# Reordered FF2 product groups with a second operand reload, earlier row statistics and gating, and shifted closing points in the FF1 phase

A Trainium2 kernel in raw Bass, reviewed for correctness before it was run.

## The reference

~~~python
import jax, jax.numpy as jnp
from jax import lax
import numpy as np
D_MODEL = 2048
BATCH = 1
SEQ = 512
DEPTH = 1
D_MIX = D_MODEL
D_LRU = D_MIX // 2
N_LRU_BLOCKS = 16
LRU_BLOCK = D_LRU // N_LRU_BLOCKS
CONV_WIDTH = 4
LRU_C = 8.0
D_ATT = D_MIX - D_LRU
ATT_HEAD_DIM = 128
N_ATT_HEADS = D_ATT // ATT_HEAD_DIM
Q_BLOCK = 128
D_FF = 4 * D_MODEL
N_MOD = 6
EPS = 1e-6
D_IN_PROJ = 2 * D_LRU + 3 * D_ATT + N_ATT_HEADS
kernel_name = "hymba_rglru_fox_sandwich_adaln"
def rms_norm(x, g):
    xf = x.astype(jnp.float32)
    y = xf * lax.rsqrt(jnp.mean(jnp.square(xf), axis=-1, keepdims=True) + EPS)
    return (y * g.astype(jnp.float32)).astype(x.dtype)
def modulate(h, shift, scale):
    return h * (1 + scale[:, None, :]) + shift[:, None, :]
def causal_depthwise_conv(u, w, b):
    C = u.shape[-1]
    out = lax.conv_general_dilated(
        u, w[:, None, :], window_strides=(1,), padding=[(CONV_WIDTH - 1, 0)],
        dimension_numbers=("NWC", "WIO", "NWC"), feature_group_count=C)
    return out + b
def rg_lru(xc, w_rg, b_rg, w_ig, b_ig, lam):
    B, S, C = xc.shape
    xb = xc.reshape(B, S, N_LRU_BLOCKS, LRU_BLOCK)
    r = jax.nn.sigmoid(jnp.einsum("bsni,nij->bsnj", xb, w_rg).reshape(B, S, C) + b_rg)
    i = jax.nn.sigmoid(jnp.einsum("bsni,nij->bsnj", xb, w_ig).reshape(B, S, C) + b_ig)
    log_a = -LRU_C * r.astype(jnp.float32) * jax.nn.softplus(-lam.astype(jnp.float32))
    a = jnp.exp(log_a)
    mult = jnp.sqrt(-jnp.expm1(2.0 * log_a))
    bx = mult * (i * xc).astype(jnp.float32)
    def combine(left, right):
        a1, b1 = left
        a2, b2 = right
        return a1 * a2, a2 * b1 + b2
    _, h = lax.associative_scan(combine, (a, bx), axis=1)
    return h.astype(xc.dtype)
def fox_attention(q, k, v, log_f):
    B, S, H, Dh = q.shape
    n_blocks = S // Q_BLOCK
    F = jnp.cumsum(log_f, axis=1).transpose(0, 2, 1)
    qb = q.reshape(B, n_blocks, Q_BLOCK, H, Dh).transpose(1, 0, 2, 3, 4)
    Fq = F.reshape(B, H, n_blocks, Q_BLOCK).transpose(2, 0, 1, 3)
    key_pos = jnp.arange(S)
    scale = Dh ** -0.5
    def attend_block(args):
        qi, Fi, blk = args
        s = jnp.einsum("bqhd,bkhd->bhqk", qi, k, preferred_element_type=jnp.float32) * scale
        bias = Fi[..., :, None] - F[..., None, :]
        q_pos = blk * Q_BLOCK + jnp.arange(Q_BLOCK)
        causal = key_pos[None, :] <= q_pos[:, None]
        logits = jnp.where(causal, s + bias, -jnp.inf)
        p = jax.nn.softmax(logits, axis=-1)
        return jnp.einsum("bhqk,bkhd->bqhd", p.astype(v.dtype), v)
    out = lax.map(attend_block, (qb, Fq, jnp.arange(n_blocks)))
    return out.transpose(1, 0, 2, 3, 4).reshape(B, S, H, Dh)
def setup_inputs(seed: int = 0) -> dict:
    key = jax.random.key(seed)
    ks = jax.random.split(key, 24)
    L, D = DEPTH, D_MODEL
    nrm = jax.random.normal
    def gain(k, n):
        return 1.0 + 0.05 * nrm(k, (L, n), jnp.float32)
    a0 = jax.random.uniform(ks[12], (L, D_LRU), jnp.float32, minval=0.9, maxval=0.999)
    return {
        "x": nrm(ks[0], (BATCH, SEQ, D), jnp.float32),
        "c": nrm(ks[1], (BATCH, D), jnp.float32),
        "w_ada": 0.5 * nrm(ks[2], (L, D, N_MOD * D), jnp.float32) * D ** -0.5,
        "b_ada": 0.01 * nrm(ks[3], (L, N_MOD * D), jnp.float32),
        "g_pre_mix": gain(ks[4], D),
        "g_post_mix": gain(ks[5], D),
        "g_pre_mlp": gain(ks[6], D),
        "g_post_mlp": gain(ks[7], D),
        "w_in": nrm(ks[8], (L, D, D_IN_PROJ), jnp.float32) * D ** -0.5,
        "conv_w": nrm(ks[9], (L, CONV_WIDTH, D_LRU), jnp.float32) * CONV_WIDTH ** -0.5,
        "conv_b": 0.01 * nrm(ks[10], (L, D_LRU), jnp.float32),
        "w_rg": nrm(ks[11], (L, N_LRU_BLOCKS, LRU_BLOCK, LRU_BLOCK), jnp.float32) * LRU_BLOCK ** -0.5,
        "b_rg": 0.01 * nrm(ks[13], (L, D_LRU), jnp.float32),
        "w_ig": nrm(ks[14], (L, N_LRU_BLOCKS, LRU_BLOCK, LRU_BLOCK), jnp.float32) * LRU_BLOCK ** -0.5,
        "b_ig": 0.01 * nrm(ks[15], (L, D_LRU), jnp.float32),
        "lru_lambda": jnp.log(a0) - jnp.log1p(-a0),
        "b_forget": jax.random.uniform(ks[16], (L, N_ATT_HEADS), jnp.float32, minval=1.0, maxval=4.0),
        "g_lru_out": gain(ks[17], D_LRU),
        "g_att_out": gain(ks[18], D_ATT),
        "w_out": nrm(ks[19], (L, D_MIX, D), jnp.float32) * D_MIX ** -0.5,
        "w_ff1": nrm(ks[20], (L, D, D_FF), jnp.float32) * D ** -0.5,
        "w_ff2": nrm(ks[21], (L, D_FF, D), jnp.float32) * D_FF ** -0.5,
    }
def reference(x, c, w_ada, b_ada, g_pre_mix, g_post_mix, g_pre_mlp, g_post_mlp, w_in, conv_w, conv_b,
              w_rg, b_rg, w_ig, b_ig, lru_lambda, b_forget, g_lru_out, g_att_out, w_out, w_ff1, w_ff2):
    B, S, _ = x.shape
    c_act = jax.nn.silu(c)
    split_at = [D_LRU, 2 * D_LRU, 2 * D_LRU + D_ATT, 2 * D_LRU + 2 * D_ATT, 2 * D_LRU + 3 * D_ATT]
    for l in range(DEPTH):
        mod = c_act @ w_ada[l] + b_ada[l]
        sh1, sc1, gt1, sh2, sc2, gt2 = jnp.split(mod, N_MOD, axis=-1)
        h = modulate(rms_norm(x, g_pre_mix[l]), sh1, sc1)
        proj = h @ w_in[l]
        u_lru, u_gate, q, k, v, f_logit = jnp.split(proj, split_at, axis=-1)
        xc = causal_depthwise_conv(u_lru, conv_w[l], conv_b[l])
        y_lru = rg_lru(xc, w_rg[l], b_rg[l], w_ig[l], b_ig[l], lru_lambda[l]) * jax.nn.gelu(u_gate)
        q = q.reshape(B, S, N_ATT_HEADS, ATT_HEAD_DIM)
        k = k.reshape(B, S, N_ATT_HEADS, ATT_HEAD_DIM)
        v = v.reshape(B, S, N_ATT_HEADS, ATT_HEAD_DIM)
        log_f = jax.nn.log_sigmoid((f_logit + b_forget[l]).astype(jnp.float32))
        y_att = fox_attention(q, k, v, log_f).reshape(B, S, D_ATT)
        y = jnp.concatenate([rms_norm(y_lru, g_lru_out[l]), rms_norm(y_att, g_att_out[l])], axis=-1) @ w_out[l]
        x = x + gt1[:, None, :] * rms_norm(y, g_post_mix[l])
        h = modulate(rms_norm(x, g_pre_mlp[l]), sh2, sc2)
        y = jnp.square(jax.nn.relu(h @ w_ff1[l])) @ w_ff2[l]
        x = x + gt2[:, None, :] * rms_norm(y, g_post_mlp[l])
    return x
_drawn_inputs = setup_inputs
def setup_inputs(seed=0):
    import zlib
    import numpy as np
    out = dict(_drawn_inputs(seed))
    spreads = {}
    factors = {'b_ada': 3.546,
     'g_pre_mix': 3.179,
     'g_post_mix': 3.594,
     'g_pre_mlp': 3.634,
     'g_post_mlp': 3.89,
     'conv_b': 8.0,
     'b_rg': 57.955,
     'b_ig': 48.554,
     'g_lru_out': 5.506,
     'g_att_out': 5.555}
    for name, (base, spread) in spreads.items():
        noise = np.random.default_rng([zlib.crc32(name.encode()), seed]).standard_normal(out[name].shape)
        drawn = base * np.exp(spread * noise) if base else spread * noise
        out[name] = __import__('jax').numpy.asarray(drawn.astype(out[name].dtype))
    for name, factor in factors.items():
        out[name] = (out[name] * factor).astype(out[name].dtype)
    return out
~~~

## The kernel before

This version passed the check below.

Parts that the change does not touch are left out, as marked.

~~~python
from contextlib import ExitStack
import concourse.bass as bass
from concourse import mybir
F32 = mybir.dt.float32
F32R = mybir.dt.float32r
ALU = mybir.AluOpType
ACT = mybir.ActivationFunctionType
AX = mybir.AxisListType.X
P = 128
EPS = 1e-6
LRU_C = 8.0
MASKED = -1e30
RING = 4
COLS = 512
LAG = 3
TAKE_LAG = 2
def hybrid_layer(nc, x, c, w_ada, b_ada, g_pre_mix, g_post_mix, g_pre_mlp, g_post_mlp, w_in, conv_w, conv_b,
                 w_rg, b_rg, w_ig, b_ig, lru_lambda, b_forget, g_lru_out, g_att_out, w_out, w_ff1, w_ff2, out):
    S, D = x.shape[1], x.shape[2]
    D_LRU, D_ATT, D_FF = conv_b.shape[1], g_att_out.shape[1], w_ff1.shape[2]
    HEADS = b_forget.shape[1]
    DH = D_ATT // HEADS
    CW = conv_w.shape[1]
    LB = w_rg.shape[2]
    KT = D // P
    NT = S // P
    CT = D_LRU // P
    CHUNKS = 16
    FF = D_FF // CHUNKS
    FT = FF // P
# ... lines 31 to 34 left out
    PASSES = [(4, 0, 2), (5, 2, 4), (None, 4, 8)]
    FIRST_UNITS, P_UNIT, Q_UNIT, BACK_UNIT = [], {}, {}, {}
# ... lines 37 to 46 left out
    DONE_PAIRS = {gi: j1 for gi, _, j1 in PASSES if gi is not None}
    V_FROM = [DONE_PAIRS.get(gi, 0) for gi in range(8)]
    START = [8 * gi - sum(V_FROM[:gi]) for gi in range(9)]
    U_LAST = len(FIRST_UNITS)
    U_PROJ = U_LAST + 2
    U_ATT = U_PROJ + START[8]
    U_OUT = U_ATT + HEADS
    U_MLP = U_OUT + 24
    REST = [(2, 0), (0, 1), (1, 1), (2, 1), (3, 0), (3, 1)]
    def ada_after(n):
        u = n - U_OUT
        e = n - U_PROJ
        return (e >= 0) - (14 <= e < 16) + (6 <= e < 14 or 22 <= e < 26 or 29 <= e < 45) + (3 <= u < 18 and u % 4 != 2)
    stream, main_pos, ada_pos, ada_of = [], {}, {}, {}
    def put_units(n):
# ... lines 62 to 77 left out
    POS_MLP = len(stream)
    assert len(ada_pos) == 16 * 8
    CONV = 16
    BLOCKS = D_FF // 256
    FIRST = 4
    U_A = U_MLP + CONV
    U_B = U_A + 7 * (BLOCKS - FIRST)
    GROUPS = 16
    U_END = U_B + 14 * GROUPS
    G_LAST = U_END - 14
    for n in range(U_MLP, U_A):
        main_pos[n] = len(stream)
        ada_of[n] = []
        stream.append(("w", n))
    P1, P5, P6, P3, P7, P2, P4 = range(7)
    OPERAND = {P1: 0, P5: 3, P6: 4, P3: 5, P7: 6, P2: 2, P4: 1}
    KINDS = [(P1, P5, P6, P3, P7, P2, P4)] * (GROUPS - 1) + [(P1, P2, P5, P6, P3, P7, P4)]
    X_PRODUCTS = (P1, P6, P7, P4)
    SUM_INDEX = {P5: 0, P6: 1, P7: 2, P4: 3}
    CLOSE_AT = {b: {4: 8, 5: 15, BLOCKS - 1: 7 * (BLOCKS - 4) + 3}.get(b, 7 * (b - 3)) for b in range(3, BLOCKS)}
    def a_unit(n):
        return divmod(n - U_A, 7)
    def b_unit(n):
        g, s = divmod(n - U_B, 14)
        return g, KINDS[g][s // 2], s % 2
    def sum_count(n):
        if n < U_B:
            blk, pos = a_unit(n)
            return 4 * blk + pos
        g, kind, h = b_unit(n)
        return 4 * (BLOCKS - FIRST) + 8 * g + 2 * SUM_INDEX[kind] + h + 1
    def made_of_sums(n):
        if n >= U_END:
# ... lines 111 to 114 left out
    def reads_before(m):
        return m + (m > 7 * GROUPS - 2)
    SUMS_AT = {14: 0, 20: 1, 26: 2, 28: 3, 30: 4, 34: 5, 39: 6, 43: 7, 51: 8, 57: 9}
    SUMS_IN = {0: 3, 1: 7, 2: 2, 3: 3, 4: 1, 5: 7, 6: 1, 7: 3, 8: 5, 9: 7}
    ADA_COL = [base * D + g * COLS for base in (4, 2, 3, 5) for g in range(4)]
    COLUMNS = {cg: i for i, cg in enumerate((0, 1, 2, 3, 8, 9, 10, 11))}
    ROWS = {cg: i for i, cg in enumerate((4, 5, 6, 7, 12, 13, 14, 15))}
    ACC_AT = {m: (m - 6) % 3 if 8 <= m < 12 else m % 2 for m in range(24)}
    PE_ROWS = {0: (10, 11, 14, 15)}
    DVE_ROWS = [[k for k in range(16) if k not in PE_ROWS.get(j, ())] for j in range(8)]
    def dve_rows(j, k=0):
        return sum(len(rows) for rows in DVE_ROWS[:j]) + (sum(row < k for row in DVE_ROWS[j]) if k else 0)
    def pe_rows(j, k):
        return sum((i, row) < (j, k) for i, rows in PE_ROWS.items() for row in rows)
    READ_BY = {m: max([i + 1 for i in range(m) if ACC_AT[i] == ACC_AT[m]], default=0) for m in range(24)}
    def width(n):
# ... lines 131 to 137 left out
    with ExitStack() as ctx:
        def sb(name, shape, dt=F32):
            return ctx.enter_context(nc.sbuf_tensor(name, shape, dt))
        def sem(name):
            return ctx.enter_context(nc.semaphore(name))
        def overlay(*specs):
            with ExitStack() as phase:
                return [phase.enter_context(nc.sbuf_tensor(n, s, d)) for n, s, d in specs]
# ... lines 146 to 165 left out
        G_PRE_MIX, G_PRE_MLP, CONVW, CONVB, B_RG, B_IG, LAMBDA, G_LRU, G_ATT = 0, 16, 32, 64, 72, 80, 88, 96, 104
# ... lines 167 to 193 left out
        w2_tiles, = overlay(("w2_tiles", [P, 2, 2, 2 * COLS], F32))
        _, y2 = overlay(("pad11", [P, 32 * 256], F32), ("y2", [P, NT, D], F32))
        _, op, G2 = overlay(("pad12", [P, 80 * 256], F32), ("op", [P, 7, 2, 4, 256], F32R), ("G2", [P, D], F32))
        _, x1r_a, _, x1r_b, _, x1r_c, gated = overlay(
# ... lines 198 to 211 left out
        def h_sum_of(kt):
            return x_tok[:, kt // 4, kt % 4 * COLS:(kt % 4 + 1) * COLS]
        def tile_cols(row, part):
            return row.rearrange("p (s r c) -> p s r c", s=2, r=2)[:, :, part, :]
        def h_part(kt, part):
# ... lines 217 to 230 left out
        def b_source(n):
            g, kind, h = b_unit(n)
            return {P1: b_tile[0], P3: b_tile[2], P2: b_tile[3], P7: b_tile[1]}.get(kind, b_sum)[:, h, :]
        def tile_count(kappa):
            return 16 * (kappa // 3 + 1)
# ... lines 236 to 242 left out
        def pairs_of(g, kind):
            p = g % 2
            if kind in X_PRODUCTS:
                return pairs[0] if (g, kind) == (GROUPS - 1, P4) else pairs[2 * p]
            return pairs[2 * (1 - p) + 1] if kind == P2 else pairs[2 * p + 1]
        def a_bank(blk, pos):
            return banks[4 * (blk % 2) + {P3: 1, P5: 1, P2: 2}.get(pos, 0)][:, 0:256]
        def y_cols(t, side, r):
            return slice(side * (D // 2) + r * COLS, side * (D // 2) + (r + 1) * COLS)
        with ExitStack() as whole:
            banks = [whole.enter_context(nc.psum_tensor(f"bank{b}", [P, COLS], F32)) for b in range(8)]
        pairs = [ctx.enter_context(nc.psum_tensor(f"pair{b}", [P, 2, COLS], F32)) for b in range(4)]
        SET_P, SET_Q = banks[:4], banks[4:]
        f_scr = nc.dram_tensor("f_scratch", [HEADS, S], F32, kind="Internal").ap()
        k_scr = nc.dram_tensor("k_scratch", [2 * 4, P, S], F32, kind="Internal").ap()
        x1_scr = nc.dram_tensor("x1_scratch", [S, D], F32, kind="Internal").ap()
        gate_scr = nc.dram_tensor("gate_scratch", [2, D], F32, kind="Internal").ap()
        u_scr = nc.dram_tensor("u_scratch", [8, P, 7, 2, 4, 256], F32, kind="Internal").ap()
# ... lines 261 to 309 left out
        w2_in = sem("w2_in")
        op_in = [sem(f"op_in{i}") for i in range(7)]
        u_stored = [sem(f"u_stored{i}") for i in range(2)]
        w1_first_lo, first_half = sem("w1_first_lo"), sem("first_half")
        t_sum, t_ready = sem("t_sum"), sem("t_ready")
        w_sum, c_copied, c_added, y_read = (sem(n) for n in ("w_sum", "c_copied", "c_added", "y_read"))
        relu_done, u_done, u_sum, op_hi_ready, op_lo_ready = (
            sem(n) for n in ("relu_done", "u_done", "u_sum", "op_hi_ready", "op_lo_ready"))
# ... lines 318 to 321 left out
        TURNED = [(0, 0), (0, 1), (0, 2), (0, 3), (1, 0), (1, 1), (1, 2), (2, 0), (2, 1), (2, 2), (2, 3), (3, 0),
                  (3, 1), (3, 2), (1, 3), (3, 3)]
        BY_ACT = [(0, 0), (0, 1), (0, 2), (0, 3), (2, 0), (2, 1), (2, 2), (3, 1), (3, 2), (1, 3), (3, 3)]
        BY_DVE = [(1, 0), (3, 0), (2, 3), (1, 1), (1, 2)]
        def turn_bank(t, g):
            if t % 2 == 0:
                return SET_P[g]
            return {(1, 3): SET_Q[1], (3, 3): SET_Q[0]}.get((t, g), SET_Q[g])
        def turned_wait(engine, t, g):
            if (t, g) in BY_ACT:
# ... lines 332 to 339 left out
        SCORE_AT = {3: (banks[4], 0), 2: (banks[5], 0), 0: (banks[5], 3 * P), 1: (banks[6], 0)}
        LP_AT = [0, P, 3 * P, 6 * P]
        PT_PSUM = {0: (banks[4], 0), 1: (banks[5], 0), 3: (banks[5], 3 * P), 2: (banks[6], 0)}
        PT_AT = {0: 0, 1: 4 * P, 3: 7 * P, 2: 8 * P}
        @block.sync
        def _(sp):
# ... lines 346 to 356 left out
            def source(n):
# ... lines 358 to 369 left out
                if n < U_OUT:
                    g, v = divmod(n - U_ATT, 4)
                    return rows(w_out2, v * 2 * P, g * COLS)
                if n < U_MLP:
                    r, v = divmod(n - U_OUT, 4)
                    g, half = REST[r]
                    return rows(w_out2, half * D_LRU + v * 2 * P, g * COLS)
                chunk, j = divmod(n - U_MLP, 8)
                if chunk == 0:
                    return rows(w_ff12, j * 2 * P, 0)
                return rows(w_ff12, j % 4 * 4 * P, (2 + j // 4) * 256, 4, 256)
            def load_tile(kappa):
                blk, par = divmod(kappa, 2)
                cols = slice((FIRST + blk) * 256, (FIRST + blk + 1) * 256)
                sp.dma_start(k_tile[kappa % 3], w_ff12[:, cols].rearrange("(j e p) n -> e p j n", e=2, p=P)[par]
                             ).then_inc(tile_in[kappa % 3], 16)
            def load_w2(g, which):
                K, r = divmod(g, 2)
                half, side = ((0, 0), (0, 1), (1, 1), (1, 0))[which]
                c0 = side * (D // 2) + r * COLS
                src = w_ff22[K * 1024:(K + 1) * 1024, c0:c0 + COLS].rearrange("(b e p) n -> e p b n", e=2, p=P)[half]
                sp.dma_start(b_tile[which].rearrange("p h (b n) -> p (h b) n", n=COLS), src
                             ).then_inc((tile_in[2], w2_in, tile_in[0], tile_in[1])[which], 16)
            def load_operand(K, kind):
                f = OPERAND[kind]
                sp.dma_start(op[:, f].rearrange("p a b n -> p (a b n)").bitcast(F32), u_scr[K, :, f].rearrange("p a b n -> p (a b n)")
                             ).then_inc(op_in[kind], 16)
            def load_init(m):
                if m > 8:
                    sp.wait_ge(acc_first, m - 8)
# ... lines 400 to 404 left out
            def load(pos):
# ... lines 406 to 410 left out
                if kind == "ada":
                    cg, r = divmod(n, 8)
                    src = w_ada2[:, ADA_COL[cg]:ADA_COL[cg] + COLS].rearrange("(p k) n -> p k n", p=P)[:, 2 * r:2 * r + 2]
                else:
# ... lines 415 to 418 left out
            def start_quarter(j, q):
# ... lines 420 to 422 left out
                if i >= 4:
                    sp.wait_ge(row_added, dve_rows(j - 1, 4 * q + 4))
                    if any(k // 4 == q for k in PE_ROWS.get(j - 1, ())):
                        sp.wait_ge(rows_taken, pe_rows(j - 1, 4 * q + 4))
                for part, base in enumerate((D, 0)):
# ... lines 428 to 439 left out
            for pos in range(main_pos[U_LAST], POS_MLP):
                load(pos)
            for n in range(U_MLP, U_A):
                load(main_pos[n])
            sp.wait_ge(lo_ready, U_MLP + 14)
            load_tile(0)
            sp.wait_ge(lo_ready, U_A)
            load_tile(1)
            stored_through(sp, 2)
            load_tile(2)
            for kappa in range(3, 2 * (BLOCKS - FIRST)):
                blk, par = divmod(kappa, 2)
                if par:
                    sp.wait_ge(w_sum, 4 * blk)
                    sp.wait_ge(lo_ready, U_A + 7 * (blk - 1) + 1)
                else:
                    sp.wait_ge(lo_ready, U_A + 7 * (blk - 1))
                load_tile(kappa)
            sp.wait_ge(lo_ready, U_B - 7)
            load_w2(0, 0)
            sp.wait_ge(w_sum, 4 * (BLOCKS - FIRST))
            load_w2(0, 2)
            sp.wait_ge(unit_used, U_B - 6)
            load_w2(0, 1)
            for b in (2, 3):
                stored_through(sp, b)
            sp.wait_ge(unit_used, U_B - 4)
            load_operand(0, P1)
            load_operand(0, P5)
            sp.wait_ge(unit_used, U_B - 1)
            load_operand(0, P6)
            load_operand(0, P3)
            sp.wait_ge(lo_ready, U_B)
            load_w2(0, 3)
            load_operand(0, P7)
            for g in range(GROUPS - 1):
                K, r = divmod(g, 2)
                G = U_B + 14 * g
                def refill(kind):
                    if r:
                        sp.wait_ge(unit_used, G + 2 * kind + 2)
                        if kind == P1:
                            for b in (4 * K + 6, 4 * K + 7):
                                stored_through(sp, b)
                        load_operand(K + 1, kind)
                def summed(kind):
                    sp.wait_ge(w_sum, sum_count(G + 2 * kind + 1))
                sp.wait_ge(lo_ready, G + 2)
                summed(P5)
                load_w2(g + 1, 0)
                if g == 0:
                    load_operand(0, P2)
                refill(P1)
                refill(P5)
                sp.wait_ge(lo_ready, G + 2 * P3 + 2)
                summed(P7)
                if g == 0:
                    load_operand(0, P4)
                load_w2(g + 1, 2)
                refill(P6)
# ... lines 500 to 508 left out
            for t in range(NT):
                for part in range(2):
                    sp.wait_ge(out_ready, 2 * t + part + 1)
                    sp.dma_start(tile_cols(out2[t * P:(t + 1) * P, :], part), tile_cols(x1r[t], part)).then_inc(stored, 16)
            sp.wait_ge(stored, 16 * 2 * NT)
        @block.tensor
        def _(pe):
# ... lines 516 to 519 left out
            def feature_major(bank_of, w, act_hi, act_lo, kt, n_kt, blocks=range(4), first=0, free=None):
                hi, lo = w
                for m in blocks:
                    for what in (free or {}).get(m, []):
                        pe.wait_ge(*what)
                    b, cols = bank_of[m], slice(m * P, (m + 1) * P)
# ... lines 526 to 529 left out
            def token_major(bank_of, w, act_hi, act_lo, kt, n_kt, tiles=range(NT), free=None):
                hi, lo = w
                for t in tiles:
                    for what in (free or {}).get(t, []):
                        pe.wait_ge(*what)
                    b, tok = bank_of[t], slice(t * P, (t + 1) * P)
# ... lines 536 to 544 left out
            def column_job(m, bank):
                sums_ready(m)
                for b in range(4):
                    block_ = acc_of(m)[:, b * P:(b + 1) * P]
                    if m < 8:
                        last = pe.matmul(bank[:, b:b + 1], block_, ones[:, 0:1], start=m not in PE_ROWS,
                                         stop=m not in PE_ROWS or b == 3)
                    else:
                        last = pe.transpose(bank[:, b * P:(b + 1) * P], block_, ident[:, :])
                last.then_inc(acc_read, 1)
            def take_rows(j, rows, bank):
                if rows[0] == PE_ROWS[j][0]:
                    pe.matmul(bank[:, 0:4], ident[:, :], g_row[:, 0:4], start=True, stop=False)
                for k in rows:
                    q, r = divmod(k, 4)
                    pe.wait_ge(gst_in[q], 32 * (j + 1))
                    row = gst[q][:, r].rearrange("p a b -> p (a b)")
# ... lines 562 to 672 left out
            GATES_AFTER = {U_PROJ: [0], U_PROJ + 1: [1], U_PROJ + 2: [2], U_PROJ + 3: [3], U_PROJ + 5: [4, 5], U_PROJ + 7: [6, 7]}
# ... lines 674 to 768 left out
            SUMS_READ = {1: (mod_read, 8 + 7), 2: (mod_read, 8 + 8), 3: (gate_ready, 5), 4: (gate_ready, 6), 5: (gate_ready, 7)}
            for r, (g, half) in enumerate(REST):
# ... lines 771 to 805 left out
                for t in range(NT):
                    for v in range(4):
                        n = U_OUT + 4 * r + v
                        unit_ready(n)
                        for k in range(2):
                            last = token_major(bank_of, w_tile(n % RING, k), act_hi, act_lo, 2 * v + k, CT, [t],
                                               free=None if v or k else free)
                        if t == NT - 1:
                            last.then_inc(unit_used, 1)
                        elif v == 3:
                            last.then_inc(mix_tile, 1)
            def turn_x1(t, g):
                pe.wait_ge(x1_done, 4 * t + g + 1)
                for before in {(2, g): [(0, g)], (3, g): [(1, g)], (1, 3): [(3, 1)], (3, 3): [(3, 0)]}.get((t, g), []):
                    turned_wait(pe, *before)
                for k in range(4):
# ... lines 822 to 861 left out
            for q in range(KT - 2):
                if q == 0:
                    first_piece()
                else:
# ... lines 866 to 868 left out
                    w1_piece(q)
                for t, g in {0: TURNED[12:13], 1: TURNED[13:14], 2: TURNED[14:]}.get(q, []):
                    turn_x1(t, g)
                if q == 8:
# ... lines 873 to 881 left out
            def w1_block(u):
                b, v = divmod(u, 4)
                n = U_MLP + u
                unit_ready(n)
# ... lines 886 to 899 left out
            def first_product(n):
                blk, pos = a_unit(n)
                unit_ready(n)
                if n == U_A + 1:
                    pe.wait_ge(t_ready, 8)
                if pos == P1:
                    pe.wait_ge(relu_done, {0: 1, 1: 3}.get(blk, blk + 3))
                elif pos == P5 and blk >= 2:
                    pe.wait_ge(c_added, 3 * (blk - 2) + 1)
# ... lines 909 to 928 left out
                last.then_inc(unit_used, 1)
            for n in range(U_A, U_B):
                first_product(n)
            def half_product(n, tiles, start=True):
                g, kind, h = b_unit(n)
                bank, f = pairs_of(g, kind), OPERAND[kind]
                fresh = kind in (P1, P5, P2) or (g, kind) == (GROUPS - 1, P4)
                for k in range(2):
                    hi, lo = w_tile(n % RING, k)
# ... lines 938 to 944 left out
            def banks_read(g, kind):
                at = 7 * g + 1
                before = {P1: 7 * (g - 1), P5: 7 * g - 1, P2: 7 * (g - 1) + 4,
                          P6: at + KINDS[g].index(P1), P3: at + KINDS[g].index(P5), P7: at + KINDS[g].index(P6),
                          P4: at + KINDS[g].index(P7) if g < GROUPS - 1 else 7 * g}[kind]
                if g == 0 and kind == P1:
                    pe.wait_ge(relu_done, BLOCKS - 1)
                    pe.wait_ge(c_added, 3 * (BLOCKS - FIRST - 1))
                elif g == 0 and kind == P2:
                    pe.wait_ge(c_added, 3 * (BLOCKS - FIRST))
                elif g == 1 and kind == P1:
                    pe.wait_ge(relu_done, BLOCKS)
                elif before > 0:
                    pe.wait_ge(y_read, before)
            for n in range(U_B, U_END - 2):
                g, kind, h = b_unit(n)
                if h == 0:
                    banks_read(g, kind)
                    if g % 2 == 0:
                        pe.wait_ge(op_in[kind], 16 * (g // 2 + 1))
                unit_ready(n)
                half_product(n, range(2)).then_inc(unit_used, 1)
            banks_read(GROUPS - 1, P4)
            for h in range(2):
                unit_ready(U_END - 2 + h)
                last = half_product(U_END - 2 + h, range(1))
            last.then_inc(out_tile, 1)
            pe.wait_ge(y_read, reads_before(7 * GROUPS - 1))
            pe.matmul(pairs[0][:, 1, :], ident[:, :], y2[:, NT - 1, y_cols(NT - 1, 0, 1)], start=True, stop=False, skip_group_check=True)
            for h in range(2):
                last = half_product(U_END - 2 + h, range(1, 2), start=False)
            last.then_inc(out_tile, 1)
        @block.scalar
        def _(act):
# ... lines 979 to 1078 left out
            for n in range(U_LAST, U_ATT + LAG):
# ... lines 1080 to 1093 left out
                e = n - U_PROJ
                for ch in {3: [0], 4: [1], 5: [2], 6: [3], 8: [4, 5], 10: [6, 7]}.get(e, []):
                    sigmoids(ch)
                for ch in {7: [0, 1, 2, 3], 11: [4, 5], 12: [6, 7]}.get(e, []):
                    decay(ch)
                if e == 13:
# ... lines 1100 to 1268 left out
            def rectify(b):
                blk = b - FIRST
                act.wait_ge(unit_used, U_A + 7 * blk + 7)
                stored_through(act, b - 1)
                step(act.activation(u_forms[:, 3, :], a_bank(blk, P4), ACT.Relu))
# ... lines 1274 to 1279 left out
            def operand_high(b):
# ... lines 1281 to 1285 left out
                else:
                    stored_through(act, b - 1)
                    if b == 3:
                        act.wait_ge(unit_used, U_A)
                act.activation(stage_of(b), u_forms[:, 1:8, :], ACT.Copy).then_inc(op_hi_ready, 1)
            def copy_sum(n):
                blk, pos = a_unit(n)
                act.wait_ge(unit_used, n + 1)
                act.activation(c_sums[:, blk % 2, {P1: 1, P5: 2, P6: 0}[pos], :], a_bank(blk, pos), ACT.Copy).then_inc(c_copied, 1)
            def high(n):
                if n < U_A:
                    return hi_part(n)
                if n < U_B:
# ... lines 1299 to 1315 left out
            for kt in range(KT):
                modulate(kt)
                if kt == 1:
                    hi_part(U_MLP + 1)
                for t, g in {2: BY_ACT[7:8], 3: BY_ACT[8:9], 5: BY_ACT[9:]}.get(kt, []):
                    copy_turned_x1(t, g)
                if kt >= 3 and kt % 2 and kt < KT - 1:
# ... lines 1323 to 1325 left out
            for kt in range(4, 8):
                shift_full(kt)
            high(U_MLP + 8)
            t_high(0)
            for kt in range(8, 12):
                shift_full(kt)
            high(U_MLP + 9)
            for kt in range(12, 16):
                shift_full(kt)
            high(U_MLP + 10)
            t_high(1)
            rectify_conv(0)
            square_u(0)
            high(U_MLP + 11)
            operand_high(0)
            t_high(2)
            high(U_MLP + 12)
            high(U_MLP + 13)
            t_high(3)
            high(U_MLP + 14)
            rectify_conv(1)
            square_u(1)
            high(U_MLP + 15)
            operand_high(1)
            high(U_A)
            rectify_conv(2)
            square_u(2)
            high(U_A + 1)
            operand_high(2)
            high(U_A + 2)
            squares = [0]
            def final_square(t, src, width, i):
                if squares[0]:
                    act.wait_ge(f_ssq, squares[0])
                dst = junk3[:, :, :] if width == 2 else junk3[:, 0, :]
                act.activation(dst, src, ACT.Square, accum_out=stat[:, FS + 4 * t + i:FS + 4 * t + i + 1]).then_inc(f_ssq, 1)
                squares[0] += 1
            def square_piece(t, side):
                final_square(t, y2[:, t, y_cols(t, side, 1)], 1, 2 - side)
            def final_root(t):
                act.wait_ge(row_total, NT + t + 1)
                act.activation(stat[:, FR + t:FR + t + 1], stat[:, FR + t:FR + t + 1], ACT.Sqrt, bias=eps[:, :],
                               scale=1.0 / D).then_inc(row_root, 1)
            for n in range(U_A, U_END):
                if U_A < n <= U_B and a_unit(n - 1)[1] in (P1, P5, P6):
                    copy_sum(n - 1)
                if n + 3 < U_END:
                    high(n + 3)
                for b, at in CLOSE_AT.items():
                    if n - U_A == at:
                        (rectify_conv if b < FIRST else rectify)(b)
                        square_u(b)
                    elif n - U_A == at + 2:
                        operand_high(b)
                tail = n - G_LAST
                if 1 <= tail <= 4:
                    if tail == 1:
                        act.wait_ge(y_read, 7 * (GROUPS - 1))
                    final_square(tail - 1, tile_cols(y2[:, tail - 1, :], 0), 2, 0)
                if tail == 5:
                    act.wait_ge(y_read, 7 * (GROUPS - 1) + 2)
                    square_piece(0, 0)
                    square_piece(1, 0)
                if tail == 11:
                    act.wait_ge(y_read, 7 * (GROUPS - 1) + 5)
                    square_piece(0, 1)
                    square_piece(1, 1)
            final_root(0)
            final_root(1)
            act.wait_ge(y_read, 7 * (GROUPS - 1) + 6)
            square_piece(2, 1)
            square_piece(3, 1)
            act.wait_ge(y_read, reads_before(7 * GROUPS - 1) + 1)
            square_piece(2, 0)
            final_root(2)
            act.wait_ge(out_tile, 2)
            final_square(3, pairs[0][:, 1, :], 1, 2)
            final_root(3)
        @block.vector
        def _(dve):
# ... lines 1406 to 1446 left out
            def start_row(j, k):
                q, r = divmod(k, 4)
                if r == 0:
                    dve.wait_ge(gst_in[q], 32 * (j + 1))
# ... lines 1451 to 1470 left out
            def ada_unit(a):
                cg, r = divmod(a, 8)
                slot, count = place(ada_pos[a])
                dve.wait_ge(raw_in[slot], count)
# ... lines 1475 to 1576 left out
            def softmax_rows(h):
                dve.wait_ge(nf_in[h % 2], 16 * (h // 2 + 1))
                dve.wait_ge(nfm_ready, h + 1)
                for e, i in enumerate((1, 0, 2, 3)):
# ... lines 1581 to 1585 left out
                    L = LP[:, LP_AT[i]:LP_AT[i] + (i + 1) * P]
# ... lines 1587 to 1594 left out
                for i in (3, 2, 1, 0):
                    L = LP[:, LP_AT[i]:LP_AT[i] + (i + 1) * P]
# ... lines 1597 to 1767 left out
            def operand_sums(b):
                dve.wait_ge(u_done, b + 1)
                F = u_forms
# ... lines 1771 to 1776 left out
            def operand_low(b):
                dve.wait_ge(op_hi_ready, b + 1)
                F = u_forms[:, 1:8, :]
                dve.tensor_tensor(F.bitcast(F32R), F, stage_of(b).bitcast(F32), ALU.subtract).then_inc(op_lo_ready, 1)
            def low(n):
                if n < U_A:
                    return lo_part(n)
                dve.wait_ge(hi_ready, n + 1)
# ... lines 1785 to 1788 left out
                dve.tensor_tensor(out_, w, hi.bitcast(F32), ALU.subtract).then_inc(lo_ready, 1)
            def total(n):
                if n < U_B:
                    blk, pos = a_unit(n)
# ... lines 1793 to 1834 left out
                        args = b_sum[:, h], b_tile[3][:, h], b_sum[:, h], ALU.subtract
                dve.tensor_tensor(*args).then_inc(w_sum, 1)
            def add_sum(n):
                blk, pos = a_unit(n)
                dve.wait_ge(unit_used, n + 1)
                dve.wait_ge(c_copied, 3 * blk + {P3: 3, P7: 2, P2: 1}[pos])
                s = c_sums[:, blk % 2, {P3: 0, P7: 2, P2: 1}[pos], :]
                dve.tensor_tensor(s, s, a_bank(blk, pos), ALU.add).then_inc(c_added, 1)
            TARGETS = {P1: (0, 0), P5: (1, 1), P6: (0, 1), P3: (0, 1), P7: (1, 1), P2: (0, 0), P4: (1, 0)}
            def read_product(m):
                g, i = divmod(m, 7)
                kind = KINDS[g][i]
                K, r = divmod(g, 2)
                dve.wait_ge(unit_used, U_B + 2 * m + 2)
                if m:
                    dve.wait_ge(y_read, reads_before(m))
                targets = [(1, 0)] * ((g, kind) == (GROUPS - 1, P7)) + [TARGETS[kind]]
                for th, side in targets:
                    y = y2[:, 2 * th:2 * th + 2, y_cols(0, side, r)]
                    bank = pairs_of(g, kind)[:, :, :]
                    if K == 0 and kind in (P1, P5, P6, P4):
                        ins = dve.tensor_copy(y, bank)
                    else:
                        ins = dve.tensor_tensor(y, y, bank, ALU.add)
                    ins.then_inc(y_read, 1)
            scale_turned(0)
            copy_turned_x1(*BY_DVE[2])
            for kt in range(KT):
# ... lines 1863 to 1876 left out
                if kt == 14:
                    t_sums(0)
            low(U_MLP + 8)
            t_low(0)
            t_sums(1)
            low(U_MLP + 9)
            t_low(1)
            t_sums(2)
            low(U_MLP + 10)
            operand_sums(0)
            low(U_MLP + 11)
            t_low(2)
            operand_low(0)
            t_sums(3)
            low(U_MLP + 12)
            low(U_MLP + 13)
            t_low(3)
            low(U_MLP + 14)
            operand_sums(1)
            low(U_MLP + 15)
            operand_low(1)
            low(U_A)
            total(U_A + 1)
            operand_sums(2)
            low(U_A + 1)
            total(U_A + 2)
            operand_low(2)
            total(U_A + 3)
            gates = [0]
            def gate_piece(dst, src, cols):
                g = G2[:, :] if cols is None else G2[:, cols]
                if cols is None:
                    g = tile_cols(g, 0)
                dve.tensor_tensor(dst, src, g, ALU.mult).then_inc(y2_gated, 1)
                gates[0] += 1
                return gates[0]
            gated_at = {}
            def gate_first(t):
                dve.wait_ge(f_ssq, t + 1)
                if t == 0:
                    dve.wait_ge(g2_in, 16)
                y = tile_cols(y2[:, t, :], 0)
                gated_at[t, 0] = gate_piece(y, y, None)
            def gate_inside(t, side, square):
                dve.wait_ge(f_ssq, square)
                cols = y_cols(t, side, 1)
                gated_at[t, 1] = gate_piece(y2[:, t, cols], y2[:, t, cols], cols)
            for n in range(U_A, U_END):
                if n + 2 < U_END:
                    low(n + 2)
                if U_A < n <= U_B and a_unit(n - 1)[1] in (P3, P7, P2):
                    add_sum(n - 1)
                if n > U_B and (n - U_B) % 2 == 0:
                    read_product((n - U_B) // 2 - 1)
                if made_of_sums(n + 4):
                    total(n + 4)
                for b, at in CLOSE_AT.items():
                    if n - U_A == at + 1:
                        operand_sums(b)
                    elif n - U_A == at + 3:
                        operand_low(b)
                tail = n - G_LAST
                for t in {3: [0], 4: [1], 5: [2, 3]}.get(tail, []):
                    gate_first(t)
                if tail in (6, 11):
                    for t in range(2):
                        gate_inside(t, 0 if tail == 6 else 1, (5 if tail == 6 else 7) + t)
            def sum_squares(t, square):
                dve.wait_ge(f_ssq, square)
                dve.tensor_reduce(stat[:, FR + t:FR + t + 1], stat[:, FS + 4 * t:FS + 4 * t + 3], AX, ALU.add).then_inc(row_total, 1)
            def scale_known(t):
                dve.wait_ge(row_root, NT + t + 1)
                step(dve.reciprocal(stat[:, FR + t:FR + t + 1], stat[:, FR + t:FR + t + 1]))
                dve.wait_ge(x1r_in, 16 * NT)
            def finish(t):
                for part in range(2):
                    dve.wait_ge(y2_gated, gated_at[t, part])
                    out_cols = tile_cols(x1r[t], part)
                    source = gated[:, t % 2, :, :] if part and t >= 2 else tile_cols(y2[:, t, :], part)
                    dve.scalar_tensor_tensor(out_cols, source, stat[:, FR + t:FR + t + 1], out_cols,
                                             ALU.mult, ALU.add).then_inc(out_ready, 1)
# ... lines 1958 to 1960 left out
            finish(0)
            last = y2[:, 2, y_cols(2, 0, 1)]
            dve.wait_ge(out_tile, 1)
            dve.wait_ge(y_read, reads_before(7 * GROUPS - 1))
            dve.tensor_tensor(last, last, pairs[0][:, 0, :], ALU.add).then_inc(y_read, 1)
            dve.wait_ge(y_read, reads_before(7 * GROUPS - 1) + 1)
            gate_piece(gated[:, 0, 0, :], last, y_cols(2, 0, 1))
            gated_at[2, 1] = gate_piece(gated[:, 0, 1, :], y2[:, 2, y_cols(2, 1, 1)], y_cols(2, 1, 1))
            gate_piece(gated[:, 1, 1, :], y2[:, 3, y_cols(3, 1, 1)], y_cols(3, 1, 1))
            scale_known(1)
            finish(1)
# ... lines 1972 to 1980 left out
        def _(pool):
# ... lines 1982 to 2090 left out
            def store_forms(b):
                K, i = divmod(b, 4)
                pool.wait_ge(op_hi_ready, b + 1)
                pool.dma_start(u_scr[K, :, :, 0, i, :], stage_of(b).bitcast(F32)).then_inc(u_stored[b % 2], 16)
# ... lines 2095 to 2108 left out
_INS = ['x', 'c', 'w_ada', 'b_ada', 'g_pre_mix', 'g_post_mix', 'g_pre_mlp', 'g_post_mlp', 'w_in', 'conv_w', 'conv_b',
        'w_rg', 'b_rg', 'w_ig', 'b_ig', 'lru_lambda', 'b_forget', 'g_lru_out', 'g_att_out', 'w_out', 'w_ff1', 'w_ff2']
def kernel(**inputs):
# ... lines 2112 to 2117 left out
    for name in _INS:
        a = _np.ascontiguousarray(inputs[name])
        arrays[f"in_{name}_dram"] = a
        args.append(nc.dram_tensor(f"in_{name}_dram", a.shape, _mybir.dt.from_np(a.dtype), kind="ExternalInput").ap())
    shape = tuple(inputs["x"].shape)
    args.append(nc.dram_tensor("out_0_dram", shape, _mybir.dt.float32, kind="ExternalOutput").ap())
# ... lines 2124 to 2127 left out
~~~

## The change

The second MLP product accumulates 16 groups, each a pair of a 1024-row slice `K` and a column half `r`. The new `GROUP` table runs the last three as (7,0), (7,1), (6,1), so the `r = 0` columns are complete one group earlier and their squares and gating overlap group 14. `NEW_K` marks the groups whose operand set differs from the previous one, and it drives the reloads from `u_scr` and the waits for them. In the first MLP product, the closing of blocks 3 to 6 and the work around `U_A` are respaced so that weight splitting is not held up.

~~~diff
--- before.py
+++ after.py
@@ -91,11 +91,13 @@
         stream.append(("w", n))
     P1, P5, P6, P3, P7, P2, P4 = range(7)
     OPERAND = {P1: 0, P5: 3, P6: 4, P3: 5, P7: 6, P2: 2, P4: 1}
     KINDS = [(P1, P5, P6, P3, P7, P2, P4)] * (GROUPS - 1) + [(P1, P2, P5, P6, P3, P7, P4)]
+    GROUP = [divmod(g, 2) for g in range(GROUPS - 3)] + [(7, 0), (7, 1), (6, 1)]
+    NEW_K = [g == 0 or GROUP[g][0] != GROUP[g - 1][0] for g in range(GROUPS)]
     X_PRODUCTS = (P1, P6, P7, P4)
     SUM_INDEX = {P5: 0, P6: 1, P7: 2, P4: 3}
-    CLOSE_AT = {b: {4: 8, 5: 15, BLOCKS - 1: 7 * (BLOCKS - 4) + 3}.get(b, 7 * (b - 3)) for b in range(3, BLOCKS)}
+    CLOSE_AT = {b: {3: 2, 4: 10, 5: 16, 6: 22, BLOCKS - 1: 7 * (BLOCKS - 4) + 3}.get(b, 7 * (b - 3)) for b in range(3, BLOCKS)}
     def a_unit(n):
         return divmod(n - U_A, 7)
     def b_unit(n):
         g, s = divmod(n - U_B, 14)
@@ -383,9 +385,9 @@
                 cols = slice((FIRST + blk) * 256, (FIRST + blk + 1) * 256)
                 sp.dma_start(k_tile[kappa % 3], w_ff12[:, cols].rearrange("(j e p) n -> e p j n", e=2, p=P)[par]
                              ).then_inc(tile_in[kappa % 3], 16)
             def load_w2(g, which):
-                K, r = divmod(g, 2)
+                K, r = GROUP[g]
                 half, side = ((0, 0), (0, 1), (1, 1), (1, 0))[which]
                 c0 = side * (D // 2) + r * COLS
                 src = w_ff22[K * 1024:(K + 1) * 1024, c0:c0 + COLS].rearrange("(b e p) n -> e p b n", e=2, p=P)[half]
                 sp.dma_start(b_tile[which].rearrange("p h (b n) -> p (h b) n", n=COLS), src
@@ -472,17 +474,17 @@
             sp.wait_ge(lo_ready, U_B)
             load_w2(0, 3)
             load_operand(0, P7)
             for g in range(GROUPS - 1):
-                K, r = divmod(g, 2)
+                K_next = GROUP[g + 1][0]
                 G = U_B + 14 * g
                 def refill(kind):
-                    if r:
+                    if NEW_K[g + 1]:
                         sp.wait_ge(unit_used, G + 2 * kind + 2)
                         if kind == P1:
-                            for b in (4 * K + 6, 4 * K + 7):
+                            for b in (4 * K_next + 2, 4 * K_next + 3):
                                 stored_through(sp, b)
-                        load_operand(K + 1, kind)
+                        load_operand(K_next, kind)
                 def summed(kind):
                     sp.wait_ge(w_sum, sum_count(G + 2 * kind + 1))
                 sp.wait_ge(lo_ready, G + 2)
                 summed(P5)
@@ -959,10 +961,10 @@
             for n in range(U_B, U_END - 2):
                 g, kind, h = b_unit(n)
                 if h == 0:
                     banks_read(g, kind)
-                    if g % 2 == 0:
-                        pe.wait_ge(op_in[kind], 16 * (g // 2 + 1))
+                    if NEW_K[g]:
+                        pe.wait_ge(op_in[kind], 16 * sum(NEW_K[:g + 1]))
                 unit_ready(n)
                 half_product(n, range(2)).then_inc(unit_used, 1)
             banks_read(GROUPS - 1, P4)
             for h in range(2):
@@ -1347,13 +1349,13 @@
             square_u(1)
             high(U_MLP + 15)
             operand_high(1)
             high(U_A)
+            high(U_A + 1)
             rectify_conv(2)
             square_u(2)
-            high(U_A + 1)
+            high(U_A + 2)
             operand_high(2)
-            high(U_A + 2)
             squares = [0]
             def final_square(t, src, width, i):
                 if squares[0]:
                     act.wait_ge(f_ssq, squares[0])
@@ -1377,12 +1379,12 @@
                         square_u(b)
                     elif n - U_A == at + 2:
                         operand_high(b)
                 tail = n - G_LAST
-                if 1 <= tail <= 4:
-                    if tail == 1:
-                        act.wait_ge(y_read, 7 * (GROUPS - 1))
-                    final_square(tail - 1, tile_cols(y2[:, tail - 1, :], 0), 2, 0)
+                if 1 <= tail + 14 <= 4:
+                    if tail + 14 == 1:
+                        act.wait_ge(y_read, 7 * (GROUPS - 2))
+                    final_square(tail + 13, tile_cols(y2[:, tail + 13, :], 0), 2, 0)
                 if tail == 5:
                     act.wait_ge(y_read, 7 * (GROUPS - 1) + 2)
                     square_piece(0, 0)
                     square_piece(1, 0)
@@ -1843,9 +1845,9 @@
             TARGETS = {P1: (0, 0), P5: (1, 1), P6: (0, 1), P3: (0, 1), P7: (1, 1), P2: (0, 0), P4: (1, 0)}
             def read_product(m):
                 g, i = divmod(m, 7)
                 kind = KINDS[g][i]
-                K, r = divmod(g, 2)
+                K, r = GROUP[g]
                 dve.wait_ge(unit_used, U_B + 2 * m + 2)
                 if m:
                     dve.wait_ge(y_read, reads_before(m))
                 targets = [(1, 0)] * ((g, kind) == (GROUPS - 1, P7)) + [TARGETS[kind]]
@@ -1896,13 +1898,13 @@
             low(U_MLP + 15)
             operand_low(1)
             low(U_A)
             total(U_A + 1)
+            total(U_A + 2)
+            low(U_A + 1)
+            total(U_A + 3)
             operand_sums(2)
-            low(U_A + 1)
-            total(U_A + 2)
             operand_low(2)
-            total(U_A + 3)
             gates = [0]
             def gate_piece(dst, src, cols):
                 g = G2[:, :] if cols is None else G2[:, cols]
                 if cols is None:
@@ -1935,13 +1937,13 @@
                         operand_sums(b)
                     elif n - U_A == at + 3:
                         operand_low(b)
                 tail = n - G_LAST
-                for t in {3: [0], 4: [1], 5: [2, 3]}.get(tail, []):
+                for t in {-11: [0], -7: [1], -3: [2], 5: [3]}.get(tail, []):
                     gate_first(t)
-                if tail in (6, 11):
+                if tail in (7, 11):
                     for t in range(2):
-                        gate_inside(t, 0 if tail == 6 else 1, (5 if tail == 6 else 7) + t)
+                        gate_inside(t, 0 if tail == 7 else 1, (5 if tail == 7 else 7) + t)
             def sum_squares(t, square):
                 dve.wait_ge(f_ssq, square)
                 dve.tensor_reduce(stat[:, FR + t:FR + t + 1], stat[:, FS + 4 * t:FS + 4 * t + 3], AX, ALU.add).then_inc(row_total, 1)
             def scale_known(t):
~~~

## The check

The check is the build for the chip, then a run in the instruction-level simulator with its race detector on. The run must end, and the outputs must be finite and agree with the reference within bounds. The ways it can end:

A. it passes
B. a data race: two accesses to the same memory (SBUF, PSUM or DRAM) that nothing orders, a PSUM bank conflict among them
C. a semaphore race: a wait that different increments can meet, or an increment or clear that is not ordered with a wait and can change what the wait sees
D. deadlock or hang: instructions wait on each other for ever, whether the build finds the cycle, the simulator stops, or the run times out
E. NaN or inf turns up in an output or on the way
F. wrong values: finite, but they differ from the reference by more than the check allows
G. a read of memory that was never written or still holds another tile's data, or an access out of bounds
H. the build refuses the kernel: no space, an operand or instruction that the hardware rules do not allow, or a check of the builder such as low-precision accumulation
I. the chip stops the program with an error

## The review, before the run

**Group table.** `GROUP` gives (0,0) … (6,0) for g = 0..12, then (7,0), (7,1), (6,1). All 16 pairs appear once. `NEW_K` is true at g = 0, 2, 4, 6, 8, 10, 12, 13 and 15, so each operand is now loaded nine times. `load_w2` and `read_product` both use the table. `K == 0` still falls at g = 0 and 1, so the first-touch `tensor_copy` into `y2` holds.

**Operand reload, writer side.** `op` holds one set of seven operands. `refill(kind)` waits `unit_used >= G + 2 * kind + 2`, which is the end of that kind's product in group g. Groups 0..14 run the kinds in index order, so the overwrite is safe. The stored blocks `4 * K_next + 2` and `+ 3` equal the old `4 * K + 6` and `+ 7`. The second load of K = 6 asks for counts already passed.

**Operand reload, reader side.** In `for n in range(U_B, U_END - 2)` the PE waits `op_in[kind]` for `16 * sum(NEW_K[:g + 1])`. That is 128 at g = 13 and 144 at g = 15, matching 8 and 9 loads.

That loop stops two units short. The last two units are P4 of group 15, and their first token half runs after it with only `banks_read(GROUPS - 1, P4)`, `unit_ready(U_END - 2 + h)` and `half_product`.
- `banks_read` waits on `y_read`.
- `unit_ready` concerns the weight tile.
- None of these is a wait on `op_in[P4]`.

Before the change, group 15 reused group 14's K = 7 operands, so no wait was needed. Now `NEW_K[15]` is true. At g = 14 the refill of P4 becomes eligible at `unit_used >= U_B + 14 * 15` and writes `op[:, 1]` by DMA with K = 6. The PE reads `op[:, 1]` in units `U_END - 2` and `U_END - 1`, for both token halves.

The PE's last wait on `op_in[P4]` is for 128, in group 13. Nothing waits for 144. Waits on the other six `op_in` semaphores do not help. The Trainium skill's "DMA: Bandwidth & Descriptors" says only the full completion count shows that a DMA's data landed, and that sharing a queue is not a substitute for waiting on it. The transfer has about twelve units of time to land, so the numbers may well be right, but the write and the read are unordered. This place deserves the least trust.

**Deadlock through group 15's kind order.** P2 is second there. Its refill waits for the end of P2 in group 14, which does not depend on group 15. This can stall but not hang.

**Tail statistics.** The last `r = 0` product is m = 97, and ACT waits `y_read` 98. DVE issues that read at the start of group 14, ahead of ACT's wait. `f_ssq` still counts 1..4 for the first pieces, then 5..8. The gates at tail −11, −7, −3 and 5 wait for 1..4, and `gate_inside` still waits for 5..8. Groups 14 and 15 write only `r = 1` columns, so gating `r = 0` in place is safe. `G2` is needed earlier and its load is not shown, which leaves a small risk.

**FF1 order.** The totals and lows around `U_A` now match the loop's steady order, `low(n + 2)` then `total(n + 4)`. `rectify_conv(3)` moves behind the `copy_sum` of units `U_A` and `U_A + 1`. Besides their weights, those units need `relu_done` 1 and `t_ready` only. Closings at 10, 16 and 22 come before the P1 units at 14, 21 and 28, which need `relu_done` 5, 6 and 7. `stored_through(b - 1)` still guards `u_forms`. `c_sums` alternates by block, and each rectify precedes the copy two blocks later.

**Numerics, shapes, space.** Only the accumulation order changes; no buffer is added.

Chances: A 6%, B 83%, C 2%, D 4%, E 1%, F 2%, G 1%, H 1%, I 0%.

Forecast: B

## The result

The version failed with a data race.

~~~text
RaceCondition: Single-core race (core 0)
READ(op) without proper synchronization with prior op WRITE(op) that updates op_in6 to 144, but this READ only waited on op_in6 >= 128. The prior op is SDMA packets on HWDGE queue of SP (qSPDynamicHW) engines 0,1,2,3,4,5,6,7,8,9,10,11,12,13,14,15 (#540 on engine 0).
Prior Instruction I-1168 :  SP DMACopy wait:S[unit_used]>=536 out=[dt.float32@op_set+2048:[[14336, 128], [1, 2048]]] in=[dt.float32@u_scratch_set+11012096:[[14336, 128], [1, 2048]]] queue=qSPDynamicHW mode=Copy oob_is_err=True cce_op=AluOpType.bypass single_packet=False ant_dge_precooked=True  update:S[op_in6]+=16
Current Instruction I-13343 :  PE Matmult wait:S[lo_ready]>=549 out=[dt.float32@pair0_set:[[1024, 128], [1, 512]]] in=[dt.float32r@w_hi_set:[[4096, 128], [1, 512]], dt.float32r@op_set+3072:[[14336, 128], [1, 128]]] start_tensor_calc=True stop_tensor_calc=False tile_size=(128, 128) tile_position=(0, 0) 
~~~

## The repair

A later version passed the same check. Against the failing version:

~~~diff
--- before.py
+++ after.py
@@ -961,18 +961,19 @@
             for n in range(U_B, U_END - 2):
                 g, kind, h = b_unit(n)
                 if h == 0:
                     banks_read(g, kind)
                     if NEW_K[g]:
                         pe.wait_ge(op_in[kind], 16 * sum(NEW_K[:g + 1]))
                 unit_ready(n)
                 half_product(n, range(2)).then_inc(unit_used, 1)
             banks_read(GROUPS - 1, P4)
+            pe.wait_ge(op_in[P4], 16 * sum(NEW_K))
             for h in range(2):
                 unit_ready(U_END - 2 + h)
                 last = half_product(U_END - 2 + h, range(1))
             last.then_inc(out_tile, 1)
             pe.wait_ge(y_read, reads_before(7 * GROUPS - 1))
             pe.matmul(pairs[0][:, 1, :], ident[:, :], y2[:, NT - 1, y_cols(NT - 1, 0, 1)], start=True, stop=False, skip_group_check=True)
             for h in range(2):
                 last = half_product(U_END - 2 + h, range(1, 2), start=False)
             last.then_inc(out_tile, 1)
~~~

## Why

**Fault.** The new table makes group 15 use a different operand set from group 14. `[(7, 0), (7, 1), (6, 1)]` puts K = 7 in group 14 and K = 6 in group 15, so `NEW_K[15]` is true. The load side follows: for g = 14, `if NEW_K[g + 1]:` lets `refill(kind)` reload each operand with K = 6.

On the tensor engine the matching wait, `pe.wait_ge(op_in[kind], 16 * sum(NEW_K[:g + 1]))`, stands inside `for n in range(U_B, U_END - 2):`. The last two units, both halves of P4 in group 15, lie outside that loop. They come after `banks_read(GROUPS - 1, P4)`, whose branches wait on `y_read`, `relu_done` or `c_added` and never on `op_in`.

In the old version group 15 reused group 14's K = 7 operands, so the peeled units needed no wait of their own.

**The numbers.**
- `NEW_K` is true at g = 0, 2, 4, 6, 8, 10, 12, 13 and 15. P4 is therefore loaded nine times, and `op_in[P4]`, printed as `op_in6`, ends at 144.
- The loop's last wait on it for P4 falls in group 13, at 16 * 8 = 128. These are the message's `144` and `128`.
- The racing write carries `wait:S[unit_used]>=536`. `refill(P4)` at g = 14 waits for `U_B + 14 * 14 + 2 * 6 + 2`, so U_B is 326 and `U_END` is 550.
- The write covers 2048 elements at `op_set+2048`. One form is 2 * 4 * 256 = 2048 elements, so this is form 1, which is `OPERAND[P4]`.
- The read carries `wait:S[lo_ready]>=549`. Taken as the wait for unit 548 (`low(n)` adds one per unit), it is the first half of P4 in group 15. Its offset 3072 lies inside the written range.

**Order of events.** The tensor engine finishes P4 of group 14. The sync engine may then issue the ninth P4 load, once the earlier waits in its own program are met. The tensor engine runs the twelve units 536 to 547, six kinds of group 15, each of which waits for its own operand at 144. It then reads `op[:, 1]` with nothing that waits for P4's load. The other six loads of that trip are issued before this one, so their semaphores say nothing about it.

**Repair.** One added line, `pe.wait_ge(op_in[P4], 16 * sum(NEW_K))`, waits for 144 before unit 548. Since the tensor engine's program runs on from there, it also covers the later `range(1, 2)` pass over the second token half.

This is a cure: 144 is the full count of that very load. Earlier P4 loads cannot make up the count, because each new one is issued only after the products that had waited for the previous load. It adds no cycle either: the load's own wait is for units that stand earlier in the tensor engine's program, and the repaired version ran to its end.

The repaired version keeps `CLOSE_AT`, the moves around `U_A`, the earlier squares and the gating. They needed no change to cure the failure, since that version passes with them.

**Not settled.** The message does not show whether the failing run would have given wrong numbers. The transfer had at most twelve units in which to land, since part of the sync engine's program before it is left out, and no output comparison is shown.

## On a chip

It could do harm: the tensor engine may read P4's operand for K = 7, or a mixture, against weights for K = 6, and sum a finite wrong product into columns 512 to 1023 of token tiles 2 and 3 with no error; the row statistics then carry it to the rest of those rows. The skill page "DMA: Bandwidth & Descriptors" says that only the full completion count shows that a transfer has landed. Up to twelve units lie between issue and read, so a bad read may be rare, but nothing rules it out, and no chip run is shown.

## The review in hindsight

The review was right in both letter and place. The deciding step was to count `NEW_K` to nine loads and then compare the loop bound `U_END - 2` with the units still to be run: "Nothing waits for 144." It also checked why the old version was safe, since group 15 then shared group 14's operands, and that turned the peeled units from harmless into suspect.

At least one step rested on lines that are not printed, and proved right. "`unit_ready` concerns the weight tile" was stated as fact, although the body of `unit_ready` and part of `half_product` are left out. The tool's "only waited on op_in6 >= 128" shows that neither made the tensor engine wait for 144 before this read.

## What to carry to other kernels

When a schedule change makes a buffer be loaded again in the last trip of a loop, look for readers peeled out of that loop and check that a wait for the new load stands before each of them on the reading engine. Write down the final count of every load semaphore and find the wait that asks for exactly that count before the first read of the last load's data. A peeled tail that was safe because it reused data from the trip before loses that safety once the data is reloaded, and waits on the semaphores of neighbouring buffers loaded before it do not replace the missing one.
